# Earlier start-up loads, filler matmuls on the tensor engine, and an attention pipeline one head deeper

A Trainium2 kernel in raw Bass, reviewed for correctness before it was run.

## The reference

~~~python
import jax, jax.numpy as jnp
from jax import lax
import numpy as np
D_MODEL = 1024
BATCH = 1
SEQ = 256
DEPTH = 2
HEAD_DIM = 64
ROPE_THETA = 10000.0
Q_BLOCK = 128
MLA_HEADS = 4
MLA_NOPE = 64
MLA_ROPE = 32
MLA_V = 64
MLA_Q_LORA = 256
MLA_KV_LORA = 128
MOBA_HEADS = 6
MOBA_BLOCK = 256
MOBA_TOPK = 3
MOBA_Q_CHUNK = 32
DIL_HEADS = 6
DIL_PAIRS = ((128, 1), (512, 4), (2048, 16))
MLA_W = MLA_HEADS * MLA_V
MOBA_W = MOBA_HEADS * HEAD_DIM
DIL_W = DIL_HEADS * HEAD_DIM
MIX_W = MLA_W + MOBA_W + DIL_W
SPLITS = (MLA_Q_LORA, MLA_KV_LORA, MLA_ROPE, 3 * MOBA_W, 3 * DIL_W)
N_IN = sum(SPLITS)
N_EXPERTS = 64
N_GROUPS = 8
EXP_PER_GROUP = N_EXPERTS // N_GROUPS
TOP_K = 2
D_EXPERT = 256
MOE_BLOCK = 128
ALPHA = (2 * DEPTH) ** 0.25
BETA = (8 * DEPTH) ** -0.25
LN_EPS = 1e-5
RMS_EPS = 1e-6
kernel_name = "hymba_mla_moba_dilated_grouped_moe"
def layer_norm(x, g, b):
    xf = x.astype(jnp.float32)
    mu = xf.mean(-1, keepdims=True)
    var = jnp.square(xf - mu).mean(-1, keepdims=True)
    return ((xf - mu) * lax.rsqrt(var + LN_EPS) * g + b).astype(x.dtype)
def rms_norm(x, g):
    xf = x.astype(jnp.float32)
    return (xf * lax.rsqrt(jnp.square(xf).mean(-1, keepdims=True) + RMS_EPS) * g).astype(x.dtype)
def rope_tables(n_pos, dim):
    inv = ROPE_THETA ** (-jnp.arange(0, dim, 2, dtype=jnp.float32) / dim)
    ang = jnp.arange(n_pos, dtype=jnp.float32)[:, None] * inv[None, :]
    return jnp.cos(ang), jnp.sin(ang)
def apply_rope(x, cos, sin):
    x1, x2 = jnp.split(x.astype(jnp.float32), 2, axis=-1)
    return jnp.concatenate([x1 * cos - x2 * sin, x2 * cos + x1 * sin], axis=-1).astype(x.dtype)
def causal_dense_attention(q, k, v):
    B, H, S, Dk = q.shape
    scale = Dk ** -0.5
    kpos = jnp.arange(S)
    def one_block(i):
        qb = lax.dynamic_slice_in_dim(q, i * Q_BLOCK, Q_BLOCK, axis=2)
        s = jnp.einsum('bhqd,bhkd->bhqk', qb, k, preferred_element_type=jnp.float32) * scale
        qpos = i * Q_BLOCK + jnp.arange(Q_BLOCK)
        s = jnp.where(kpos[None, :] <= qpos[:, None], s, -jnp.inf)
        p = jax.nn.softmax(s, axis=-1)
        return jnp.einsum('bhqk,bhkd->bhqd', p.astype(v.dtype), v)
    o = lax.map(one_block, jnp.arange(S // Q_BLOCK))
    return o.transpose(1, 2, 0, 3, 4).reshape(B, H, S, v.shape[-1])
def mla_attention(c_q, c_kv, k_r, q_norm, w_uq, kv_norm, w_ukv):
    B, S, _ = c_q.shape
    cos, sin = rope_tables(S, MLA_ROPE)
    q = (rms_norm(c_q, q_norm) @ w_uq).reshape(B, S, MLA_HEADS, MLA_NOPE + MLA_ROPE).transpose(0, 2, 1, 3)
    q = jnp.concatenate([q[..., :MLA_NOPE], apply_rope(q[..., MLA_NOPE:], cos, sin)], axis=-1)
    kv = (rms_norm(c_kv, kv_norm) @ w_ukv).reshape(B, S, MLA_HEADS, MLA_NOPE + MLA_V).transpose(0, 2, 1, 3)
    k_rope = apply_rope(k_r[:, None], cos, sin)
    k = jnp.concatenate([kv[..., :MLA_NOPE], jnp.broadcast_to(k_rope, (B, MLA_HEADS, S, MLA_ROPE))], axis=-1)
    v = kv[..., MLA_NOPE:]
    return causal_dense_attention(q, k, v)
def moba_attention(q, k, v):
    B, H, S, hd = q.shape
    n_kb = -(-S // MOBA_BLOCK)
    pad = ((0, 0), (0, 0), (0, n_kb * MOBA_BLOCK - S), (0, 0))
    kb = jnp.pad(k, pad).reshape(B, H, n_kb, MOBA_BLOCK, hd)
    vb = jnp.pad(v, pad).reshape(B, H, n_kb, MOBA_BLOCK, hd)
    k_mean = kb.astype(jnp.float32).mean(axis=3)
    gate = jnp.einsum('bhsd,bhnd->bhsn', q.astype(jnp.float32), k_mean)
    q_blk = jnp.arange(S) // MOBA_BLOCK
    gate = jnp.where(jnp.arange(n_kb)[None, :] < q_blk[:, None], gate, -jnp.inf)
    n_sel = min(MOBA_TOPK, n_kb)
    _, g_idx = lax.top_k(gate, n_sel)
    slot_ok = jnp.arange(n_sel)[None, :] < q_blk[:, None]
    bi = jnp.arange(B)[:, None, None, None]
    hi = jnp.arange(H)[None, :, None, None]
    scale = hd ** -0.5
    n_sk = n_sel * MOBA_BLOCK
    def one_chunk(c):
        s0 = c * MOBA_Q_CHUNK
        qc = lax.dynamic_slice_in_dim(q, s0, MOBA_Q_CHUNK, axis=2)
        idx = lax.dynamic_slice_in_dim(g_idx, s0, MOBA_Q_CHUNK, axis=2)
        ok = lax.dynamic_slice_in_dim(slot_ok, s0, MOBA_Q_CHUNK, axis=0)
        ks = kb[bi, hi, idx]
        vs = vb[bi, hi, idx]
        s_sel = jnp.einsum('bhqd,bhqnkd->bhqnk', qc, ks, preferred_element_type=jnp.float32) * scale
        s_sel = jnp.where(ok[None, None, :, :, None], s_sel, -jnp.inf).reshape(B, H, MOBA_Q_CHUNK, n_sk)
        own = s0 // MOBA_BLOCK
        k_own = lax.dynamic_slice_in_dim(kb, own, 1, axis=2)[:, :, 0]
        v_own = lax.dynamic_slice_in_dim(vb, own, 1, axis=2)[:, :, 0]
        s_own = jnp.einsum('bhqd,bhkd->bhqk', qc, k_own, preferred_element_type=jnp.float32) * scale
        qpos = s0 + jnp.arange(MOBA_Q_CHUNK)
        kpos = own * MOBA_BLOCK + jnp.arange(MOBA_BLOCK)
        s_own = jnp.where(kpos[None, :] <= qpos[:, None], s_own, -jnp.inf)
        p = jax.nn.softmax(jnp.concatenate([s_sel, s_own], axis=-1), axis=-1).astype(v.dtype)
        p_sel = p[..., :n_sk].reshape(B, H, MOBA_Q_CHUNK, n_sel, MOBA_BLOCK)
        return (jnp.einsum('bhqnk,bhqnkd->bhqd', p_sel, vs)
                + jnp.einsum('bhqk,bhkd->bhqd', p[..., n_sk:], v_own))
    o = lax.map(one_chunk, jnp.arange(S // MOBA_Q_CHUNK))
    return o.transpose(1, 2, 0, 3, 4).reshape(B, H, S, hd)
def dilated_attention(q, k, v):
    B, H, S, hd = q.shape
    scale = hd ** -0.5
    outs, lses = [], []
    for window, dil in DIL_PAIRS:
        W = window // dil
        unit = dil * W
        S_pad = -(-S // unit) * unit
        L = S_pad // dil
        nb = L // W
        def to_sub(t):
            t = jnp.pad(t, ((0, 0), (0, 0), (0, S_pad - S), (0, 0)))
            return t.reshape(B, H, L, dil, hd).transpose(0, 1, 3, 2, 4)
        def band(t):
            tp = jnp.pad(to_sub(t), ((0, 0), (0, 0), (0, 0), (W, 0), (0, 0))).reshape(B, H, dil, nb + 1, W, hd)
            return jnp.concatenate([tp[:, :, :, :-1], tp[:, :, :, 1:]], axis=4)
        qb = to_sub(q).reshape(B, H, dil, nb, W, hd)
        kw, vw = band(k), band(v)
        s = jnp.einsum('bhrnqd,bhrnkd->bhrnqk', qb, kw, preferred_element_type=jnp.float32) * scale
        ki = jnp.arange(2 * W) - W
        delta = jnp.arange(W)[:, None] - ki[None, :]
        key_abs = jnp.arange(nb)[:, None, None] * W + ki[None, None, :]
        valid = ((delta >= 0) & (delta <= W))[None] & (key_abs >= 0)
        s = jnp.where(valid[None, None, None], s, -jnp.inf)
        m = s.max(axis=-1, keepdims=True)
        e = jnp.exp(s - m)
        l = e.sum(axis=-1, keepdims=True)
        o = jnp.einsum('bhrnqk,bhrnkd->bhrnqd', e, vw.astype(jnp.float32)) / l
        lse = m + jnp.log(l)
        def back(t):
            return t.reshape(B, H, dil, L, t.shape[-1]).transpose(0, 1, 3, 2, 4).reshape(B, H, S_pad, t.shape[-1])[:, :, :S]
        outs.append(back(o))
        lses.append(back(lse))
    w = jax.nn.softmax(jnp.stack(lses, axis=0), axis=0)
    return (w * jnp.stack(outs, axis=0)).sum(axis=0).astype(q.dtype)
def hybrid_mixer(x, w_in, q_norm, w_uq, kv_norm, w_ukv, w_out):
    B, S, _ = x.shape
    h = x @ w_in
    offs = np.cumsum(SPLITS)[:-1].tolist()
    c_q, c_kv, k_r, qkv_b, qkv_c = jnp.split(h, offs, axis=-1)
    cos, sin = rope_tables(S, HEAD_DIM)
    def heads(t, n):
        return t.reshape(B, S, n, HEAD_DIM).transpose(0, 2, 1, 3)
    qb, kb, vb = [heads(t, MOBA_HEADS) for t in jnp.split(qkv_b, 3, axis=-1)]
    qc, kc, vc = [heads(t, DIL_HEADS) for t in jnp.split(qkv_c, 3, axis=-1)]
    o_a = mla_attention(c_q, c_kv, k_r, q_norm, w_uq, kv_norm, w_ukv)
    o_b = moba_attention(apply_rope(qb, cos, sin), apply_rope(kb, cos, sin), vb)
    o_c = dilated_attention(apply_rope(qc, cos, sin), apply_rope(kc, cos, sin), vc)
    o = jnp.concatenate([o_a, o_b, o_c], axis=1).transpose(0, 2, 1, 3).reshape(B, S, MIX_W)
    return o @ w_out
def route(xf, router_w, router_b):
    T = xf.shape[0]
    s = jax.nn.sigmoid((xf @ router_w).astype(jnp.float32))
    sb = (s + router_b.astype(jnp.float32)).reshape(T, N_GROUPS, EXP_PER_GROUP)
    g_sel = jnp.argmax(lax.top_k(sb, 2)[0].sum(-1), axis=-1)
    in_grp = sb[jnp.arange(T), g_sel]
    _, j = lax.top_k(in_grp, TOP_K)
    e_idx = g_sel[:, None] * EXP_PER_GROUP + j
    s_sel = jnp.take_along_axis(s, e_idx, axis=1)
    return e_idx, s_sel / s_sel.sum(-1, keepdims=True)
def moe_ffn(x, router_w, router_b, w1, w3, w2):
    B, S, D = x.shape
    T = B * S
    xf = x.reshape(T, D)
    e_idx, gates = route(xf, router_w, router_b)
    A = T * TOP_K
    e_flat = e_idx.reshape(A)
    t_flat = jnp.repeat(jnp.arange(T), TOP_K)
    order = jnp.argsort(e_flat)
    e_s, t_s, g_s = e_flat[order], t_flat[order], gates.reshape(A)[order]
    counts = jnp.bincount(e_flat, length=N_EXPERTS)
    start = jnp.cumsum(counts) - counts
    padded = (counts + MOE_BLOCK - 1) // MOE_BLOCK * MOE_BLOCK
    pend = jnp.cumsum(padded)
    dest = (pend - padded)[e_s] + (jnp.arange(A) - start[e_s])
    n_rows = A + N_EXPERTS * MOE_BLOCK
    n_blk = n_rows // MOE_BLOCK
    row_tok = jnp.full((n_rows,), T, jnp.int32).at[dest].set(t_s.astype(jnp.int32))
    row_gate = jnp.zeros((n_rows,), x.dtype).at[dest].set(g_s.astype(x.dtype))
    blk_exp = jnp.minimum(jnp.searchsorted(pend, jnp.arange(n_blk) * MOE_BLOCK, side='right'), N_EXPERTS - 1)
    x_pad = jnp.concatenate([xf, jnp.zeros((1, D), x.dtype)], axis=0)
    def one_block(args):
        toks, e = args
        xb = x_pad[toks]
        hb = jax.nn.silu(xb @ w1[e]) * (xb @ w3[e])
        return hb @ w2[e]
    y_rows = lax.map(one_block, (row_tok.reshape(n_blk, MOE_BLOCK), blk_exp)).reshape(n_rows, D)
    y = jax.ops.segment_sum(y_rows * row_gate[:, None], row_tok, num_segments=T + 1)[:T]
    return y.reshape(B, S, D)
def setup_inputs(seed: int = 0) -> dict:
    key = jax.random.key(seed)
    ks = jax.random.split(key, 17)
    def nrm(k, shape, scale):
        return jax.random.normal(k, shape, jnp.float32) * scale
    x = nrm(ks[0], (BATCH, SEQ, D_MODEL), 1.0)
    col = jnp.concatenate([
        jnp.ones((MLA_Q_LORA + MLA_KV_LORA + MLA_ROPE + 2 * MOBA_W,), jnp.float32),
        jnp.full((MOBA_W,), BETA, jnp.float32),
        jnp.ones((2 * DIL_W,), jnp.float32),
        jnp.full((DIL_W,), BETA, jnp.float32)])
    w_in = nrm(ks[1], (DEPTH, D_MODEL, N_IN), D_MODEL ** -0.5) * col
    mla_q_norm = 1.0 + nrm(ks[2], (DEPTH, MLA_Q_LORA), 0.02)
    mla_w_uq = nrm(ks[3], (DEPTH, MLA_Q_LORA, MLA_HEADS * (MLA_NOPE + MLA_ROPE)), MLA_Q_LORA ** -0.5)
    mla_kv_norm = 1.0 + nrm(ks[4], (DEPTH, MLA_KV_LORA), 0.02)
    kv_col = jnp.tile(jnp.concatenate([jnp.ones((MLA_NOPE,), jnp.float32), jnp.full((MLA_V,), BETA, jnp.float32)]), MLA_HEADS)
    mla_w_ukv = nrm(ks[5], (DEPTH, MLA_KV_LORA, MLA_HEADS * (MLA_NOPE + MLA_V)), MLA_KV_LORA ** -0.5) * kv_col
    w_out = nrm(ks[6], (DEPTH, MIX_W, D_MODEL), MIX_W ** -0.5 * BETA)
    ln1_g = 1.0 + nrm(ks[7], (DEPTH, D_MODEL), 0.02)
    ln1_b = nrm(ks[8], (DEPTH, D_MODEL), 0.02)
    router_w = nrm(ks[9], (D_MODEL, N_EXPERTS), D_MODEL ** -0.5)
    router_b = nrm(ks[10], (N_EXPERTS,), 0.01)
    moe_w1 = nrm(ks[11], (DEPTH, N_EXPERTS, D_MODEL, D_EXPERT), D_MODEL ** -0.5)
    moe_w3 = nrm(ks[12], (DEPTH, N_EXPERTS, D_MODEL, D_EXPERT), D_MODEL ** -0.5)
    moe_w2 = nrm(ks[13], (DEPTH, N_EXPERTS, D_EXPERT, D_MODEL), D_EXPERT ** -0.5 * BETA)
    ln2_g = 1.0 + nrm(ks[14], (DEPTH, D_MODEL), 0.02)
    ln2_b = nrm(ks[15], (DEPTH, D_MODEL), 0.02)
    return {"x": x, "w_in": w_in, "mla_q_norm": mla_q_norm, "mla_w_uq": mla_w_uq,
            "mla_kv_norm": mla_kv_norm, "mla_w_ukv": mla_w_ukv, "w_out": w_out,
            "ln1_g": ln1_g, "ln1_b": ln1_b, "router_w": router_w, "router_b": router_b,
            "moe_w1": moe_w1, "moe_w3": moe_w3, "moe_w2": moe_w2,
            "ln2_g": ln2_g, "ln2_b": ln2_b}
def reference(x, w_in, mla_q_norm, mla_w_uq, mla_kv_norm, mla_w_ukv, w_out, ln1_g, ln1_b,
              router_w, router_b, moe_w1, moe_w3, moe_w2, ln2_g, ln2_b):
    for l in range(DEPTH):
        mix = hybrid_mixer(x, w_in[l], mla_q_norm[l], mla_w_uq[l], mla_kv_norm[l], mla_w_ukv[l], w_out[l])
        x = layer_norm(ALPHA * x + mix, ln1_g[l], ln1_b[l])
        ffn = moe_ffn(x, router_w, router_b, moe_w1[l], moe_w3[l], moe_w2[l])
        x = layer_norm(ALPHA * x + ffn, ln2_g[l], ln2_b[l])
    return x
_drawn_inputs = setup_inputs
def setup_inputs(seed=0):
    import zlib
    import numpy as np
    out = dict(_drawn_inputs(seed))
    spreads = {}
    factors = {'mla_q_norm': 8.0, 'mla_kv_norm': 8.0}
    for name, (base, spread) in spreads.items():
        noise = np.random.default_rng([zlib.crc32(name.encode()), seed]).standard_normal(out[name].shape)
        drawn = base * np.exp(spread * noise) if base else spread * noise
        out[name] = __import__('jax').numpy.asarray(drawn.astype(out[name].dtype))
    for name, factor in factors.items():
        out[name] = (out[name] * factor).astype(out[name].dtype)
    return out
~~~

## The kernel before

This version passed the check below.

Parts that the change does not touch are left out, as marked.

~~~python
import numpy as np
DEPTH, SEQ, DM = 2, 256, 1024
P = 128
NT = SEQ // P
ROPE_THETA = 10000.0
MLA_HEADS, NOPE, ROPE, VDIM = 4, 64, 32, 64
Q_LORA, KV_LORA = 256, 128
HEADS, HD = 6, 64
GW = HEADS * HD
N_IN = Q_LORA + KV_LORA + ROPE + 6 * GW
QK = NOPE + ROPE
DC = DM // P
NE, NG, EPG, FE = 64, 8, 8, 256
BLK = 32
NB = P // BLK
BATCHES = NE // NB
MAX_ROUNDS = SEQ // BLK
ALPHA = (2 * DEPTH) ** 0.25
LN_EPS, RMS_EPS = 1e-5, 1e-6
NEG = -1e30
SK = P + SEQ
C0 = Q_LORA + KV_LORA + ROPE
IN_COLS = [(0, C0)] + [(C0 + i * GW, GW) for i in range(6)]
OUT_COLS = [(0, 352), (352, 352), (704, 320)]
DVE_STEPS = 109
DIL_PAIRS = ((128, 1), (512, 4), (2048, 16))
def shape_constants():
    parts = {}
    r = np.arange(P)
    parts["ident"] = np.eye(P)
    parts["alpha_ident"] = np.eye(P) * ALPHA
    parts["before"] = (r[:, None] < r[None, :])
# ... lines 33 to 55 left out
def program(nc, a, consts, const_at, out):
# ... lines 57 to 60 left out
    ALU, ACT = mybir.AluOpType, mybir.ActivationFunctionType
    X = mybir.AxisListType.X
    w_in = a["w_in"].rearrange("l (p c) n -> l p c n", c=DC)
    w_out = a["w_out"].rearrange("l (c p) n -> l p c n", p=P)
    w1 = a["moe_w1"].rearrange("l e (p c) f -> (l e) p (c f)", c=DC)
    w3 = a["moe_w3"].rearrange("l e (p c) f -> (l e) p (c f)", c=DC)
    w2 = a["moe_w2"].rearrange("l e (p c) d -> (l e) p (c d)", c=2)
    x_in = a["x"].rearrange("b (t p) d -> p (b t) d", p=P)
    x_out = out.rearrange("b (t p) d -> p (b t) d", p=P)
    ctx = ExitStack()
    with ctx:
        def sb(name, cols, dt=F):
            return ctx.enter_context(nc.sbuf_tensor(name, [P, cols], dt))
        CT = sb("constants", consts.shape[1])
        router = sb("router", DC * NE)[:, :].rearrange("p (c e) -> p c e", c=DC)
        router_bias = sb("router_bias", NE)
        x = sb("x", NT * DM)[:, :].rearrange("p (t d) -> p t d", t=NT)
        w13 = sb("w13", NB * 2 * DC * FE)[:, :].rearrange("p (k m c f) -> p k m c f", k=NB, m=2, c=DC)
        w2_odd = sb("w2_odd", NB * 2 * DM)[:, :].rearrange("p (k c d) -> p k c d", k=NB, c=2)
        stream_mem = sb("stream", 2 * DC * C0)
        stream = stream_mem[:, :].rearrange("p (s n) -> p s n", s=2)
        xT_mem = sb("xT", DC * SEQ)
        xT = xT_mem[:, :].rearrange("p (c t) -> p c t", c=DC)
        oT = xT
        small = sb("small", 256)
# ... lines 86 to 107 left out
        at[0] = 0
        w13_odd = part(2 * DC * FE).rearrange("p (m c f) -> p m c f", m=2, c=DC)
        xg = part(DC * P).rearrange("p (c s) -> p c s", c=DC)
        partial = part(NB * 2 * FE).rearrange("p (k n) -> p k n", k=NB)
        chosen = part(NT * P).rearrange("p (t s) -> p t s", t=NT)
# ... lines 113 to 129 left out
        def const(name, lo=0, hi=None):
            o, n = const_at[name]
            return CT[:, o + lo:o + (n if hi is None else hi)]
        ident = const("ident")
        ms, rstd = small[:, 0:8], small[:, 8:16]
        mean_var = small[:, 16:20].rearrange("p (t v) -> p t v", t=NT)
        stats = small[:, 20:56].rearrange("p (t i s) -> p t i s", t=NT, i=3)
        sumsq = small[:, 56:60]
        g_q, g_kv = small[:, 60:62], small[:, 62:63]
        red = small[:, 64:80]
        neg_max, row_sum, inv_sum = small[:, 80:112], small[:, 112:144], small[:, 144:176]
        kr = small[:, 176:240].rearrange("p (t d) -> p t d", t=NT)
        bank = [ctx.enter_context(nc.psum_tensor(f"bank{i}", [P, 512], F)) for i in range(8)]
        score_bank = [bank[i] for i in (0, 1, 6, 7)]
        Y = [[bank[4 + 2 * t + n] for n in range(2)] for t in range(NT)]
        class Signal:
            def __init__(self, name, per_layer=0, start=0):
                self.sem, self.per_layer = ctx.enter_context(nc.semaphore(name)), per_layer
                self.start = start
        consts_in = Signal("consts_in")
        passed = Signal("passed")
        x_loaded = Signal("x_loaded")
        stored = Signal("stored")
        slot_in = [Signal(f"stream_in{s}", 5 * 16) for s in range(2)]
        mla_w_in = Signal("mla_weights_in", 4 * 16)
        ln_in = Signal("ln_scales_in", 4 * 16)
        w13_in = [Signal(f"w13_in{k}") for k in range(NB)]
        w13_odd_in = Signal("w13_odd_in")
        w2_in = [[Signal(f"w2_{parity}_in{k}") for k in range(NB)] for parity in ("even", "odd")]
        small_set, qz_zero = Signal("small_set"), Signal("qz_zero", 1)
        x_ready = Signal("x_ready", 2)
        xT_psum, xT_dve, xT_act = Signal("xT_psum", 8), Signal("xT_dve", 2), Signal("xT_act", 6)
        h_psum, h_act = Signal("h_psum", 14), Signal("h_act", 6)
        roped_ok = Signal("roped_ok", 8)
        ropT_psum, ropT_sb = Signal("ropT_psum", 8), Signal("ropT_sb", 8)
        pow_in, pow_out = Signal("pow_in", 5), Signal("pow_out", 5)
        c_norm, cT_psum, cT_sb = Signal("c_norm", 1), Signal("cT_psum", 1), Signal("cT_sb", 1)
# ... lines 167 to 181 left out
        y2_psum, y2_dve, y2_act, y_added = (
            Signal("y2_psum", start=2), Signal("y2_dve"), Signal("y2_act"), Signal("y_added", start=NT))
        dve_step, dve_batch_step = Signal("dve_step", DVE_STEPS), Signal("dve_batch_step")
        def after(eng, l, sig, n):
            eng.wait_ge(sig.sem, l * sig.per_layer + (n + sig.start))
        def plain(eng):
            eng.sem_inc(passed.sem, 1)
        def batches_before(eng, base):
            return eng.snap(base, min_val=0, max_val=DEPTH * BATCHES * MAX_ROUNDS)
        def start_batches(eng, base, l):
            after(eng, l, routed, 1)
            plain(eng)
            n = eng.value_load(iters[0:1, 0:1], min_val=BATCHES, max_val=BATCHES * MAX_ROUNDS)
            return n, batches_before(eng, base)
        block = ctx.enter_context(nc.Block())
        @block.sync
        def _(sp):
            sp.dma_start(x[:, :, :], x_in).then_inc(x_loaded.sem, 16)
            sp.dma_start(CT[:, :], consts).then_inc(consts_in.sem, 16)
            sp.dma_start(router, a["router_w"].rearrange("(p c) e -> p c e", c=DC)).then_inc(consts_in.sem, 16)
            sp.dma_start(router_bias[:, :], a["router_b"].partition_broadcast(P)).then_inc(consts_in.sem, 16)
            base = sp.alloc_register("sp_batches")
            sp.reg_mov(base, 0)
            with sp.Fori(0, DEPTH) as l:
                def stream_item(i):
                    if i < 2:
                        after(sp, l, mix_psum, 0)
                    elif i < 9:
                        after(sp, l, h_psum, 2 * (i - 1))
                    else:
                        after(sp, l, mix_psum, 2)
                    plain(sp)
                    w, (o, n) = (w_in, IN_COLS[i]) if i < 7 else (w_out, OUT_COLS[i - 7])
                    sp.dma_start(stream[:, i % 2, 0:DC * n].rearrange("p (c n) -> p c n", c=DC),
                                 w[l, :, :, o:o + n]).then_inc(slot_in[i % 2].sem, 16)
                def load_w13(e, k, parity=0):
                    odd = parity == 1 and k == 0
                    dst, landed = (w13_odd, w13_odd_in) if odd else (w13[:, k, :, :, :], w13_in[k])
                    for m, w in enumerate((w1, w3)):
# ... lines 221 to 266 left out
                            plain(sp)
                        load_w13(j & (BATCHES - 1), k, parity)
                load_w13_of(1, 1, 1)
                with sp.Fori(2, n, 2) as j_even:
                    for parity in range(2):
                        j = j_even + parity
                        load_w13_of(j, 0, parity)
                        for k in range(NB):
                            load_w2(j & (BATCHES - 1), k, parity)
                sp.reg_add(base, base, n)
            for t in range(NT):
                sp.wait_ge(x_ready.sem, 2 * DEPTH + t + 1)
                sp.dma_start(x_out[:, t, :], x[:, t, :]).then_inc(stored.sem, 16)
            sp.wait_ge(stored.sem, 16 * NT)
        @block.gpsimd
        def _(pool):
            nc.gpsimd.memset(small[:, 0:8], 1.0).then_inc(small_set.sem, 1)
            pool.wait_ge(consts_in.sem, 48)
            with pool.Fori(0, DEPTH) as l:
                after(pool, l, x_ready, 2)
                plain(pool)
                pool.dma_start(w_uq, a["mla_w_uq"].rearrange("l (c p) n -> l p c n", p=P)[l]).then_inc(mla_w_in.sem, 16)
                pool.dma_start(w_ukv, a["mla_w_ukv"][l]).then_inc(mla_w_in.sem, 16)
                pool.dma_start(g_q, a["mla_q_norm"].rearrange("l (c p) -> l p c", p=P)[l],
                              allow_slow_non_contiguous=True).then_inc(mla_w_in.sem, 16)
                pool.dma_start(g_kv, a["mla_kv_norm"].rearrange("l (c p) -> l p c", p=P)[l],
                              allow_slow_non_contiguous=True).then_inc(mla_w_in.sem, 16)
                for g in range(2):
                    nc.gpsimd.memset(qz[g][64:128, :, 0, :], 0.0)
                    last = nc.gpsimd.memset(qz[g][0:64, :, 1, :], 0.0)
                last.then_inc(qz_zero.sem, 1)
                after(pool, l, qz_zero, 1)
                plain(pool)
                def powers(i, lo, n):
                    after(pool, l, pow_in, i + 1)
                    nc.gpsimd.tensor_tensor(rstd[:, lo:lo + n], ms[:, lo:lo + n], const("minus_half", 0, n),
                                            ALU.pow).then_inc(pow_out.sem, 1)
                def load_ln(g, b):
                    plain(pool)
                    for j, name in enumerate((g, b)):
                        pool.dma_start(ln_gb[:, j, :], a[name][l].partition_broadcast(P)).then_inc(ln_in.sem, 16)
                powers(0, 0, 4)
                after(pool, l, ropT_psum, 8)
                after(pool, l, upT_psum, 4)
                load_ln("ln1_g", "ln1_b")
                powers(1, 4, 1)
                powers(2, 5, 1)
                after(pool, l, x1_ready, 2)
                load_ln("ln2_g", "ln2_b")
                powers(3, 6, 1)
                powers(4, 7, 1)
        @block.tensor
        def _(pe):
            for sig in (mix_psum, part_psum, y2_psum, y_added):
                pe.sem_inc(sig.sem, sig.start)
            base = pe.alloc_register("pe_batches")
            pe.reg_mov(base, 0)
            pe.wait_ge(consts_in.sem, 48)
            pe.wait_ge(small_set.sem, 1)
            mm = nc.tensor.matmul
            xc = x.rearrange("p t (d c) -> p t c d", c=DC)
            with pe.Fori(0, DEPTH) as l:
                def transpose_x(t, ready):
                    after(pe, l, ready, t + 1)
                    for g in range(2):
                        for c in range(4):
                            last = nc.tensor.transpose(bank[2 * t + g][:, c * P:(c + 1) * P],
                                                       xc[:, t, 4 * g + c, :], ident)
                        last.then_inc(xT_psum.sem, 1)
                def transposed(turn, t):
                    after(pe, l, xT_act, 3 * turn + 2 + t)
                    if t == 1:
                        after(pe, l, xT_dve, turn + 1)
                def project(b, tiles=range(NT)):
                    o, n = IN_COLS[b]
                    after(pe, l, slot_in[b % 2], 16 * (b // 2 + 1))
                    w = stream[:, b % 2, 0:DC * n].rearrange("p (c n) -> p c n", c=DC)
                    for t in tiles:
                        if b - 2 in (0, 3):
                            after(pe, l, h_act, (b - 2) // 3 * 2 + t + 1)
                        elif b >= 2:
                            i = (b - 3) if b < 5 else (b - 4)
                            after(pe, l, roped_ok, 2 * i + t + 1)
                        for c in range(DC):
                            last = mm(bank[(2 * b + t) % 4][:, 0:n], xT[:, c, t * P:(t + 1) * P], w[:, c, :],
                                      start=c == 0, stop=c == DC - 1)
                        last.then_inc(h_psum.sem, 1)
                def turn_roped(i0):
                    for i in (i0, i0 + 1):
# ... lines 356 to 358 left out
                        for pair in range(3):
                            last = nc.tensor.transpose(bank[4 + i % 2][:, pair * P:(pair + 1) * P],
                                                       roped[i % 2][:, pair * P:(pair + 1) * P], ident)
                        last.then_inc(ropT_psum.sem, 1)
                transpose_x(0, x_ready)
# ... lines 364 to 370 left out
                for t in range(NT):
                    for c in range(2):
                        nc.tensor.transpose(bank[4][:, c * SEQ + t * P:c * SEQ + (t + 1) * P],
                                            c0[:, t, c * P:(c + 1) * P], ident)
                    last = nc.tensor.transpose(bank[5][:, t * P:(t + 1) * P],
                                               c0[:, t, Q_LORA:Q_LORA + KV_LORA], ident)
                last.then_inc(cT_psum.sem, 1)
                project(2)
# ... lines 379 to 381 left out
                for t in range(NT):
                    for c in range(2):
                        last = mm(bank[6 + t][:, 0:MLA_HEADS * QK], cqT[:, c, t * P:(t + 1) * P], w_uq[:, c, :],
                                  start=c == 0, stop=c == 1)
                    last.then_inc(up_psum.sem, 1)
                project(3)
                for t in range(NT):
                    after(pe, l, up_act, t + 1)
                    mm(bank[6 + t][:, :], ckvT[:, t * P:(t + 1) * P], w_ukv, start=True, stop=True
                       ).then_inc(up_psum.sem, 1)
                turn_roped(2)
                project(4)
                def turn_up(src, i):
                    for t in range(NT):
# ... lines 396 to 400 left out
                        for h in range(MLA_HEADS):
                            last = nc.tensor.transpose(bank[6 + t][0:QK, h * P:(h + 1) * P], src[:, t, h, :], ident)
                        last.then_inc(upT_psum.sem, 1)
                turn_up(qan, 0)
                project(5)
                turn_up(kan, 1)
                turn_roped(4)
                project(6)
                turn_roped(6)
                after(pe, l, ropT_sb, 8)
                after(pe, l, upT_sb, 4)
                after(pe, l, h_act, 6)
                def qk(n):
                    if n < MLA_HEADS:
                        return qaT[0:QK, n, :], kaT[0:QK, n, :]
                    g, h = divmod(n - MLA_HEADS, HEADS)
                    return qz[g][:, h // 2, h % 2, :], kT[g][:, h // 2, :]
                def value(n, t):
                    if n < MLA_HEADS:
                        return va[:, t, n, :]
                    g, h = divmod(n - MLA_HEADS, HEADS)
                    return vg[g][:, t, h * HD:(h + 1) * HD]
                for n in range(19):
                    if n < 16:
                        q, k = qk(n)
                        if n >= 4:
                            after(pe, l, s_masked, n - 3)
                        s = score_bank[n % 4]
                        mm(s[:, 0:P], q[:, 0:P], k[:, 0:P], start=True, stop=True)
                        mm(s[:, P:SK], q[:, P:SEQ], k, start=True, stop=True).then_inc(s_psum.sem, 1)
                    if 2 <= n <= 17:
                        m = n - 2
                        after(pe, l, p_done, m + 1)
                        if m >= 2:
                            after(pe, l, pT_sb, m - 1)
                        for i in range(3):
                            last = nc.tensor.transpose(bank[2 + m % 2][:, i * P:(i + 1) * P],
                                                       probs[m % 4][:, i * P:(i + 1) * P], ident)
                        last.then_inc(pT_psum.sem, 1)
                    if n >= 3:
                        m = n - 3
                        after(pe, l, pT_sb, m + 1)
                        if m >= 4 and m % 2 == 0:
                            after(pe, l, o_sb, m // 2 - 1)
                        o = bank[4 + m // 2 % 2][64 * (m % 2):64 * (m % 2) + 64, :]
                        mm(o[:, 0:SEQ], value(m, 0), probsT[m % 2][:, 0:SEQ], start=True, stop=False)
                        mm(o[:, P:SEQ], value(m, 1), probsT[m % 2][:, SEQ:SK], start=False, stop=True
                           ).then_inc(o_psum.sem, 1)
                after(pe, l, o_sb, 8)
                for i, (o, w_) in enumerate(OUT_COLS):
                    s = (7 + i) % 2
                    after(pe, l, slot_in[s], 16 * ((7 + i) // 2 + 1))
                    w = stream[:, s, 0:DC * w_].rearrange("p (c n) -> p c n", c=DC)
                    for t in range(NT):
                        for c in range(DC):
                            last = mm(bank[((6, 7), (0, 1), (2, 3))[i][t]][:, 0:w_], oT[:, c, t * P:(t + 1) * P],
                                      w[:, c, :], start=c == 0, stop=c == DC - 1)
                        last.then_inc(mix_psum.sem, 1)
                for t in range(NT):
                    transpose_x(t, x1_ready)
                    transposed(1, t)
                    for c in range(DC):
                        last = mm(bank[0][:, t * NE:(t + 1) * NE], xT[:, c, t * P:(t + 1) * P], router[:, c, :],
                                  start=c == 0, stop=c == DC - 1)
                    if t == 1:
                        last.then_inc(z_psum.sem, 1)
                    for n in range(2):
                        mm(Y[t][n][:, :], const("alpha_ident"), x[:, t, n * 512:(n + 1) * 512],
                           start=True, stop=True, skip_group_check=True)
                after(pe, l, picked, 1)
                rank = bank[1]
                mm(rank[:, 0:NE], const("before"), key[:, 0, :], start=True, stop=True)
                mm(rank[:, NE:2 * NE], const("ones"), key[:, 0, :], start=True, stop=False)
                mm(rank[:, NE:2 * NE], const("before"), key[:, 1, :], start=False, stop=True)
                mm(rank[:, 2 * NE:3 * NE], const("ones"), key[:, 0, :], start=True, stop=False)
                mm(rank[:, 2 * NE:3 * NE], const("ones"), key[:, 1, :], start=False, stop=True
                   ).then_inc(rank_psum.sem, 1)
                def gather(b):
                    pe.wait_ge(chosen_ok.sem, b + 1)
                    for c in range(DC):
                        for t in range(NT):
                            last = mm(bank[2 + c // 4][:, c % 4 * P:(c % 4 + 1) * P], xc[:, t, c, :],
                                      chosen[:, t, :], start=t == 0, stop=t == 1)
                    last.then_inc(gathered.sem, 1)
                gather(batches_before(pe, base) + l)
                n, b0 = start_batches(pe, base, l)
                with pe.Fori(0, n, 2) as j:
                    for parity in range(2):
# ... lines 489 to 492 left out
                        for k in range(NB):
                            if k:
                                pe.wait_ge(w13_in[k].sem, b * 32 + 32)
                            else:
                                pe.wait_ge((w13_in[0], w13_odd_in)[parity].sem, (b0 + j) * 16 + 32)
                            w = w13_odd if k == 0 and parity else w13[:, k, :, :, :]
                            if k >= 2:
                                pe.wait_ge((part_dve if k % 2 == 0 else part_act).sem, b * 2 + 1)
                            for c in range(DC):
                                q = c % 4
                                last = mm(bank[k % 2][BLK * q:BLK * (q + 1), :], xg[:, c, BLK * k:BLK * (k + 1)],
                                          w[:, :, c, :], start=c < 4, stop=c >= 4)
                            last.then_inc(part_psum.sem, 1)
                        pe.wait_ge(part_dve.sem, b * 2 + 2)
                        pe.wait_ge(part_act.sem, b * 2 + 2)
                        for k in range(NB):
                            last = mm(bank[0][BLK * k:BLK * (k + 1), :], const("fold"), partial[:, k, :],
                                      start=True, stop=True)
                        last.then_inc(gu_psum.sem, 1)
                        pe.wait_ge(gated_ok.sem, g + 1)
                        for t in range(NT):
                            last = nc.tensor.transpose(bank[1][:, t * P:(t + 1) * P], gated[:, t, :], ident)
                        last.then_inc(scT_psum.sem, 1)
                        gather(g + 1)
# ... lines 517 to 519 left out
                        for c in range(2):
                            last = nc.tensor.transpose(bank[1][:, SEQ + c * P:SEQ + (c + 1) * P], hc[:, c, :], ident)
                        last.then_inc(hT_psum.sem, 1)
                        pe.wait_ge(hT_sb.sem, b + 1)
# ... lines 524 to 527 left out
                        for h in range(2):
                            for c in range(2):
                                for k in range(NB):
                                    last = mm(bank[2 + h][BLK * k:BLK * (k + 1), :], hT[:, c, BLK * k:BLK * (k + 1)],
                                              w2_slots[parity][k][:, c, h * 512:(h + 1) * 512], start=c == 0, stop=c == 1)
                        last.then_inc(y2_psum.sem, 1)
                        pe.wait_ge(y2_dve.sem, b + 1)
                        pe.wait_ge(y2_act.sem, b + 1)
                        for t in range(NT):
                            for h in range(2):
                                last = mm(Y[t][h][:, :], scatter[:, t * P:(t + 1) * P], y_rows[:, h * 512:(h + 1) * 512],
                                          start=False, stop=True, skip_group_check=True)
                            last.then_inc(y_added.sem, 1)
                pe.reg_add(base, base, n)
        @block.vector
        def _(v):
            base = v.alloc_register("dve_batches")
            v.reg_mov(base, 0)
            tt, ts, stt = nc.vector.tensor_tensor, nc.vector.tensor_scalar, nc.vector.scalar_tensor_tensor
            v.wait_ge(consts_in.sem, 48)
            v.wait_ge(small_set.sem, 1)
            v.wait_ge(x_loaded.sem, 16)
            nc.vector.memset(red[:, :], 0.0).then_inc(x_ready.sem, 2)
            v.wait_ge(x_ready.sem, 2)
            with v.Fori(0, DEPTH) as l:
                steps = [0]
                def link(ins, hold=False):
                    steps[0] += 1
                    ins.then_inc(dve_step.sem, 1)
                    after(v, l, dve_step, steps[0])
                    if hold:
                        plain(v)
                def signal(ins, sig, n):
                    ins.then_inc(sig.sem, 1)
                    after(v, l, sig, n)
                def copy_xT(turn):
                    after(v, l, xT_psum, 4 * turn + 3)
                    nc.vector.tensor_copy(xT[:, 0:4, P:2 * P], bank[2][:, :].rearrange("p (c t) -> p c t", c=4)
                                          ).then_inc(xT_dve.sem, 1)
# ... lines 567 to 571 left out
                def tables(dim, t, heads):
                    h = dim // 2
                    cos, sin, nsin = (const(f"{f}{dim}", t * h, (t + 1) * h) for f in ("cos", "sin", "nsin"))
                    c = cos.unsqueeze(1).unsqueeze(1).broadcast_to([P, heads, 2, h])
                    return c, sin.unsqueeze(1).broadcast_to([P, heads, h]), nsin.unsqueeze(1).broadcast_to([P, heads, h])
                def halves(ap, heads, h):
                    return ap.rearrange("p (h z d) -> p h z d", z=2, d=h)
                def rope_block(b, i0):
                    for t in range(NT):
                        i = i0 + t
                        after(v, l, h_psum, 2 * b + t + 1)
                        if i >= 2:
                            after(v, l, ropT_psum, i - 1)
                        src = halves(bank[(2 * b + t) % 4][:, 0:GW], HEADS, HD // 2)
                        signal(rope(halves(roped[i % 2], HEADS, HD // 2), src, halves(rot, HEADS, HD // 2),
                                    *tables(HD, t, HEADS)), roped_ok, i + 1)
                copy_xT(0)
                for t in range(NT):
                    after(v, l, h_act, t + 1)
                    for i, (o, n) in enumerate(((0, Q_LORA), (Q_LORA, KV_LORA))):
                        link(nc.vector.tensor_tensor_reduce(
                            out=rot[:, 0:n], in0=c0[:, t, o:o + n], in1=c0[:, t, o:o + n], scale=1.0, scalar=0.0,
                            op0=ALU.mult, op1=ALU.add, accum_out=sumsq[:, 2 * i + t:2 * i + t + 1]))
                ts(ms[:, 0:2], sumsq[:, 0:2], 1.0 / Q_LORA, RMS_EPS, ALU.mult, ALU.add)
                ts(ms[:, 2:4], sumsq[:, 2:4], 1.0 / KV_LORA, RMS_EPS, ALU.mult, ALU.add).then_inc(pow_in.sem, 1)
                after(v, l, pow_out, 1)
                for t in range(NT):
                    for i, (o, n) in enumerate(((0, Q_LORA), (Q_LORA, KV_LORA))):
                        last = ts(c0[:, t, o:o + n], c0[:, t, o:o + n], rstd[:, 2 * i + t:2 * i + t + 1], None, ALU.mult)
                last.then_inc(c_norm.sem, 1)
                for t in range(NT):
                    link(rope(halves(kr[:, t, :], 1, ROPE // 2), halves(c0[:, t, Q_LORA + KV_LORA:C0], 1, ROPE // 2),
                              halves(rot[:, 0:ROPE], 1, ROPE // 2), *tables(ROPE, t, 1)))
                    nc.vector.tensor_copy(kan[:, t, :, NOPE:QK],
                                          kr[:, t, :].unsqueeze(1).broadcast_to([P, MLA_HEADS, ROPE]))
# ... lines 607 to 659 left out
                for i, (o, w_) in enumerate(OUT_COLS):
                    for t in range(NT):
# ... lines 662 to 665 left out
                        if i == 2:
                            link(last, hold=True)
                            norm(0, t, 3, lambda h: x[:, t, h * 512:(h + 1) * 512], x1_ready, t + 1)
                copy_xT(1)
# ... lines 670 to 675 left out
                link(nc.vector.reciprocal(sg, ez))
                link(tt(sbias, sg, router_bias[:, :].unsqueeze(1).broadcast_to([P, NT, NE]), ALU.add), hold=True)
                for t in range(NT):
                    for g in range(NG):
# ... lines 680 to 764 left out
                    weigh(e_next, g + 1)
                    v.wait_ge(y2_psum.sem, b + (y2_psum.start + 1))
                    nc.vector.tensor_copy(y_rows[:, 0:512], bank[2][:, :]).then_inc(y2_dve.sem, 1)
                v.reg_add(base, base, n)
                b1 = batches_before(v, base)
                for t in range(NT):
                    v.wait_ge(y_added.sem, b1 * NT + (t + 1))
                    for h in range(2):
                        last = nc.vector.bn_stats(stats[:, t, h, :], Y[t][h][:, :])
                    link(last, hold=True)
                    norm(1, t, 2, lambda h: Y[t][h][:, :], x_ready, 2 + t + 1)
                assert steps[0] == DVE_STEPS, steps
        @block.scalar
        def _(act):
            base = act.alloc_register("act_batches")
            act.reg_mov(base, 0)
            fn = nc.scalar.activation
            act.wait_ge(consts_in.sem, 48)
            act.wait_ge(small_set.sem, 1)
            def copy(dst, src):
                return fn(dst, src, ACT.Copy)
            with act.Fori(0, DEPTH) as l:
                def copy_xT(turn):
                    for t, g in ((0, 0), (0, 1), (1, 1)):
                        after(act, l, xT_psum, 4 * turn + 2 * t + g + 1)
                        copy(xT[:, 4 * g:4 * g + 4, t * P:(t + 1) * P],
                             bank[2 * t + g][:, :].rearrange("p (c t) -> p c t", c=4)).then_inc(xT_act.sem, 1)
                def take_roped(i0, dst_q=None, dst_k=None):
                    for t in range(NT):
                        i = i0 + t
                        after(act, l, ropT_psum, i + 1)
                        src = bank[4 + i % 2][:, 0:GW].rearrange("p (i t) -> p i t", i=3)
                        cols = slice(t * P, (t + 1) * P)
                        if dst_q is not None:
                            copy(dst_q[0:64, :, 0, cols], src[0:64, :, :])
# ... lines 800 to 802 left out
                def take_values(b, dst):
                    for t in range(NT):
                        after(act, l, h_psum, 2 * b + t + 1)
                        copy(dst[:, t, :], bank[(2 * b + t) % 4][:, 0:GW]).then_inc(h_act.sem, 1)
                copy_xT(0)
                for t in range(NT):
                    after(act, l, h_psum, t + 1)
                    copy(c0[:, t, :], bank[t][:, 0:C0]).then_inc(h_act.sem, 1)
                after(act, l, mla_w_in, 64)
                after(act, l, cT_psum, 1)
                for c in range(2):
                    fn(cqT[:, c, :], bank[4][:, c * SEQ:(c + 1) * SEQ], ACT.Identity, scale=g_q[:, c:c + 1])
                fn(ckvT, bank[5][:, 0:SEQ], ACT.Identity, scale=g_kv).then_inc(cT_sb.sem, 1)
                after(act, l, qz_zero, 1)
                take_roped(0, dst_q=qz[0])
                for t in range(NT):
                    after(act, l, up_psum, t + 1)
                    copy(qan[:, t, :, :].rearrange("p h d -> p (h d)"), bank[6 + t][:, 0:MLA_HEADS * QK]
                         ).then_inc(up_act.sem, 1)
                take_values(3, vg[0])
                for t in range(NT):
                    after(act, l, up_psum, 2 + t + 1)
                    up = bank[6 + t][:, :].rearrange("p (h d) -> p h d", h=MLA_HEADS)
                    copy(kan[:, t, :, 0:NOPE], up[:, :, 0:NOPE])
                    copy(va[:, t, :, :], up[:, :, NOPE:NOPE + VDIM]).then_inc(up_act.sem, 1)
                take_roped(2, dst_k=kT[0])
                for i, dst in enumerate((qaT, kaT)):
                    for t in range(NT):
                        after(act, l, upT_psum, 2 * i + t + 1)
                        copy(dst[0:QK, :, t * P:(t + 1) * P],
                             bank[6 + t][0:QK, :].rearrange("p (h t) -> p h t", h=MLA_HEADS)).then_inc(upT_sb.sem, 1)
                take_roped(4, dst_q=qz[1])
                take_values(6, vg[1])
                take_roped(6, dst_k=kT[1])
                for n in range(21):
                    if n < 16:
                        after(act, l, s_masked, n + 1)
                        for t, (lo, hi) in enumerate(((0, P), (P, SK))):
                            c = 2 * n + t
                            total = {} if n >= MLA_HEADS + HEADS else {"accum_out": row_sum[:, c:c + 1]}
                            last = fn(probs[n % 4][:, lo:hi], probs[n % 4][:, lo:hi], ACT.Exp,
                                      bias=neg_max[:, c:c + 1], scale=-1.0, **total)
                        last.then_inc(e_done.sem, 1)
                    if 2 <= n <= 17:
                        m = n - 2
                        after(act, l, pT_psum, m + 1)
                        if m >= 2:
                            after(act, l, o_psum, m - 1)
                        copy(probsT[m % 2], bank[2 + m % 2][:, 0:SK]).then_inc(pT_sb.sem, 1)
                    if n >= 5 and n % 2 == 1:
                        i = (n - 5) // 2
                        after(act, l, o_psum, 2 * i + 2)
                        copy(oT[:, i, :], bank[4 + i % 2][:, 0:SEQ]).then_inc(o_sb.sem, 1)
                copy_xT(1)
                after(act, l, z_psum, 1)
                fn(ez, bank[0][:, 0:NT * NE].rearrange("p (t e) -> p t e", t=NT), ACT.Exp, scale=-1.0
                   ).then_inc(z_exp.sem, 1)
                def copy_gathered(g):
                    act.wait_ge(gathered.sem, g + 1)
                    copy(xg[:, 4:8, :], bank[3][:, :].rearrange("p (c s) -> p c s", c=4)).then_inc(xg_act.sem, 1)
                copy_gathered(batches_before(act, base) + l)
                n, b0 = start_batches(act, base, l)
                with act.Fori(0, n) as j:
                    b = b0 + j
                    g = b + l
                    for k in (1, 3):
                        act.wait_ge(part_psum.sem, b * NB + (part_psum.start + k + 1))
                        copy(partial[:, k, :], bank[k % 2][:, :]).then_inc(part_act.sem, 1)
                    act.wait_ge(gu_psum.sem, b + 1)
                    fn(eg, bank[0][:, 0:FE], ACT.Exp, scale=-1.0).then_inc(eg_ok.sem, 1)
                    act.wait_ge(scT_psum.sem, b + 1)
                    copy(scatter, bank[1][:, 0:SEQ]).then_inc(scT_sb.sem, 1)
                    copy_gathered(g + 1)
                    act.wait_ge(y2_psum.sem, b + (y2_psum.start + 1))
                    copy(y_rows[:, 512:1024], bank[3][:, :]).then_inc(y2_act.sem, 1)
                act.reg_add(base, base, n)
def kernel(**inputs):
    import concourse.bacc as bacc
    from concourse import mybir
    from concourse.bass_utils import run_bass_kernel_spmd
    nc = bacc.Bacc("TRN2", target_bir_lowering=False, num_devices=1)
    consts, const_at = shape_constants()
    arrays = {f"in_{k}": np.ascontiguousarray(v) for k, v in inputs.items()}
    arrays["in_constants"] = consts
    aps = {k[3:]: nc.dram_tensor(k, v.shape, mybir.dt.from_np(v.dtype), kind="ExternalInput").ap()
           for k, v in arrays.items()}
    shape = (1, SEQ, DM)
    out = nc.dram_tensor("out", shape, mybir.dt.float32, kind="ExternalOutput").ap()
# ... lines 891 to 894 left out
~~~

## The change

The change shortens the start-up path. The identity and the two halves of `x` are loaded first, the remaining constants and router tables follow from the gpsimd queue, and PE and vector wait for them later, before they first need them. Filler matmuls on the identity keep the tensor engine's clock up before the first transposes and during routing. The attention loop gives the softmax of each head one more trip before its transposes, so PE and ACT run with a lag of three heads instead of two.

~~~diff
--- before.py
+++ after.py
@@ -145,9 +145,9 @@
         class Signal:
             def __init__(self, name, per_layer=0, start=0):
                 self.sem, self.per_layer = ctx.enter_context(nc.semaphore(name)), per_layer
                 self.start = start
-        consts_in = Signal("consts_in")
+        ident_in, consts_in = Signal("ident_in"), Signal("consts_in")
         passed = Signal("passed")
         x_loaded = Signal("x_loaded")
         stored = Signal("stored")
         slot_in = [Signal(f"stream_in{s}", 5 * 16) for s in range(2)]
@@ -195,12 +195,11 @@
             return n, batches_before(eng, base)
         block = ctx.enter_context(nc.Block())
         @block.sync
         def _(sp):
-            sp.dma_start(x[:, :, :], x_in).then_inc(x_loaded.sem, 16)
-            sp.dma_start(CT[:, :], consts).then_inc(consts_in.sem, 16)
-            sp.dma_start(router, a["router_w"].rearrange("(p c) e -> p c e", c=DC)).then_inc(consts_in.sem, 16)
-            sp.dma_start(router_bias[:, :], a["router_b"].partition_broadcast(P)).then_inc(consts_in.sem, 16)
+            sp.dma_start(CT[:, 0:P], consts[:, 0:P]).then_inc(ident_in.sem, 16)
+            for t in range(NT):
+                sp.dma_start(x[:, t, :], x_in[:, t, :]).then_inc(x_loaded.sem, 16)
             base = sp.alloc_register("sp_batches")
             sp.reg_mov(base, 0)
             with sp.Fori(0, DEPTH) as l:
                 def stream_item(i):
@@ -280,8 +279,12 @@
             sp.wait_ge(stored.sem, 16 * NT)
         @block.gpsimd
         def _(pool):
             nc.gpsimd.memset(small[:, 0:8], 1.0).then_inc(small_set.sem, 1)
+            pool.wait_ge(x_loaded.sem, 16)
+            pool.dma_start(CT[:, P:], consts[:, P:]).then_inc(consts_in.sem, 16)
+            pool.dma_start(router, a["router_w"].rearrange("(p c) e -> p c e", c=DC)).then_inc(consts_in.sem, 16)
+            pool.dma_start(router_bias[:, :], a["router_b"].partition_broadcast(P)).then_inc(consts_in.sem, 16)
             pool.wait_ge(consts_in.sem, 48)
             with pool.Fori(0, DEPTH) as l:
                 after(pool, l, x_ready, 2)
                 plain(pool)
@@ -320,11 +323,14 @@
             for sig in (mix_psum, part_psum, y2_psum, y_added):
                 pe.sem_inc(sig.sem, sig.start)
             base = pe.alloc_register("pe_batches")
             pe.reg_mov(base, 0)
-            pe.wait_ge(consts_in.sem, 48)
-            pe.wait_ge(small_set.sem, 1)
             mm = nc.tensor.matmul
+            def keep_warm(n):
+                for i in range(n):
+                    mm(bank[3][:, 0:P], ident, ident, start=True, stop=True)
+            pe.wait_ge(ident_in.sem, 16)
+            keep_warm(16)
             xc = x.rearrange("p t (d c) -> p t c d", c=DC)
             with pe.Fori(0, DEPTH) as l:
                 def transpose_x(t, ready):
                     after(pe, l, ready, t + 1)
@@ -419,27 +425,27 @@
                     if n < MLA_HEADS:
                         return va[:, t, n, :]
                     g, h = divmod(n - MLA_HEADS, HEADS)
                     return vg[g][:, t, h * HD:(h + 1) * HD]
-                for n in range(19):
+                for n in range(20):
                     if n < 16:
                         q, k = qk(n)
                         if n >= 4:
                             after(pe, l, s_masked, n - 3)
                         s = score_bank[n % 4]
                         mm(s[:, 0:P], q[:, 0:P], k[:, 0:P], start=True, stop=True)
                         mm(s[:, P:SK], q[:, P:SEQ], k, start=True, stop=True).then_inc(s_psum.sem, 1)
-                    if 2 <= n <= 17:
-                        m = n - 2
+                    if 3 <= n <= 18:
+                        m = n - 3
                         after(pe, l, p_done, m + 1)
                         if m >= 2:
                             after(pe, l, pT_sb, m - 1)
                         for i in range(3):
                             last = nc.tensor.transpose(bank[2 + m % 2][:, i * P:(i + 1) * P],
                                                        probs[m % 4][:, i * P:(i + 1) * P], ident)
                         last.then_inc(pT_psum.sem, 1)
-                    if n >= 3:
-                        m = n - 3
+                    if n >= 4:
+                        m = n - 4
                         after(pe, l, pT_sb, m + 1)
                         if m >= 4 and m % 2 == 0:
                             after(pe, l, o_sb, m // 2 - 1)
                         o = bank[4 + m // 2 % 2][64 * (m % 2):64 * (m % 2) + 64, :]
@@ -455,8 +461,9 @@
                         for c in range(DC):
                             last = mm(bank[((6, 7), (0, 1), (2, 3))[i][t]][:, 0:w_], oT[:, c, t * P:(t + 1) * P],
                                       w[:, c, :], start=c == 0, stop=c == DC - 1)
                         last.then_inc(mix_psum.sem, 1)
+                pe.wait_ge(consts_in.sem, 48)
                 for t in range(NT):
                     transpose_x(t, x1_ready)
                     transposed(1, t)
                     for c in range(DC):
@@ -466,8 +473,9 @@
                         last.then_inc(z_psum.sem, 1)
                     for n in range(2):
                         mm(Y[t][n][:, :], const("alpha_ident"), x[:, t, n * 512:(n + 1) * 512],
                            start=True, stop=True, skip_group_check=True)
+                keep_warm(28)
                 after(pe, l, picked, 1)
                 rank = bank[1]
                 mm(rank[:, 0:NE], const("before"), key[:, 0, :], start=True, stop=True)
                 mm(rank[:, NE:2 * NE], const("ones"), key[:, 0, :], start=True, stop=False)
@@ -543,11 +551,10 @@
         def _(v):
             base = v.alloc_register("dve_batches")
             v.reg_mov(base, 0)
             tt, ts, stt = nc.vector.tensor_tensor, nc.vector.tensor_scalar, nc.vector.scalar_tensor_tensor
-            v.wait_ge(consts_in.sem, 48)
             v.wait_ge(small_set.sem, 1)
-            v.wait_ge(x_loaded.sem, 16)
+            v.wait_ge(x_loaded.sem, 32)
             nc.vector.memset(red[:, :], 0.0).then_inc(x_ready.sem, 2)
             v.wait_ge(x_ready.sem, 2)
             with v.Fori(0, DEPTH) as l:
                 steps = [0]
@@ -585,8 +592,9 @@
                         src = halves(bank[(2 * b + t) % 4][:, 0:GW], HEADS, HD // 2)
                         signal(rope(halves(roped[i % 2], HEADS, HD // 2), src, halves(rot, HEADS, HD // 2),
                                     *tables(HD, t, HEADS)), roped_ok, i + 1)
                 copy_xT(0)
+                v.wait_ge(consts_in.sem, 48)
                 for t in range(NT):
                     after(v, l, h_act, t + 1)
                     for i, (o, n) in enumerate(((0, Q_LORA), (Q_LORA, KV_LORA))):
                         link(nc.vector.tensor_tensor_reduce(
@@ -778,9 +786,8 @@
         def _(act):
             base = act.alloc_register("act_batches")
             act.reg_mov(base, 0)
             fn = nc.scalar.activation
-            act.wait_ge(consts_in.sem, 48)
             act.wait_ge(small_set.sem, 1)
             def copy(dst, src):
                 return fn(dst, src, ACT.Copy)
             with act.Fori(0, DEPTH) as l:
@@ -833,25 +840,25 @@
                              bank[6 + t][0:QK, :].rearrange("p (h t) -> p h t", h=MLA_HEADS)).then_inc(upT_sb.sem, 1)
                 take_roped(4, dst_q=qz[1])
                 take_values(6, vg[1])
                 take_roped(6, dst_k=kT[1])
-                for n in range(21):
+                for n in range(22):
                     if n < 16:
                         after(act, l, s_masked, n + 1)
                         for t, (lo, hi) in enumerate(((0, P), (P, SK))):
                             c = 2 * n + t
                             total = {} if n >= MLA_HEADS + HEADS else {"accum_out": row_sum[:, c:c + 1]}
                             last = fn(probs[n % 4][:, lo:hi], probs[n % 4][:, lo:hi], ACT.Exp,
                                       bias=neg_max[:, c:c + 1], scale=-1.0, **total)
                         last.then_inc(e_done.sem, 1)
-                    if 2 <= n <= 17:
-                        m = n - 2
+                    if 3 <= n <= 18:
+                        m = n - 3
                         after(act, l, pT_psum, m + 1)
                         if m >= 2:
                             after(act, l, o_psum, m - 1)
                         copy(probsT[m % 2], bank[2 + m % 2][:, 0:SK]).then_inc(pT_sb.sem, 1)
-                    if n >= 5 and n % 2 == 1:
-                        i = (n - 5) // 2
+                    if n >= 6 and n % 2 == 0:
+                        i = (n - 6) // 2
                         after(act, l, o_psum, 2 * i + 2)
                         copy(oT[:, i, :], bank[4 + i % 2][:, 0:SEQ]).then_inc(o_sb.sem, 1)
                 copy_xT(1)
                 after(act, l, z_psum, 1)
~~~

## The check

The check is the build for the chip, then a run in the instruction-level simulator with its race detector on. The run must end, and the outputs must be finite and agree with the reference within bounds. The ways it can end:

A. it passes
B. a data race: two accesses to the same memory (SBUF, PSUM or DRAM) that nothing orders, a PSUM bank conflict among them
C. a semaphore race: a wait that different increments can meet, or an increment or clear that is not ordered with a wait and can change what the wait sees
D. deadlock or hang: instructions wait on each other for ever, whether the build finds the cycle, the simulator stops, or the run times out
E. NaN or inf turns up in an output or on the way
F. wrong values: finite, but they differ from the reference by more than the check allows
G. a read of memory that was never written or still holds another tile's data, or an access out of bounds
H. the build refuses the kernel: no space, an operand or instruction that the hardware rules do not allow, or a check of the builder such as low-precision accumulation
I. the chip stops the program with an error

## The review, before the run

**Start-up semaphores.** `ident_in` receives one DMA and PE waits for 16, which is exact. `consts_in` receives three DMAs, now all from the gpsimd queue, and every waiter asks for 48, the full count.

`x_loaded` now receives two DMAs of 16 each, issued by SP back to back with nothing between them. Vector waits for 32, the full count. Pool executes `pool.wait_ge(x_loaded.sem, 16)` while both can be in flight. Sixteen can come from the first half, from the second, or from part of each. The Trainium skill's "DMA: Bandwidth & Descriptors" page says that completion is not FIFO per issuing engine, and that two DMAs in flight on one semaphore can fill each other's count.

No data depends on this wait, because it only delays the constant loads. It is still a wait that two unordered increments can meet.

The visible older code avoids this shape:
- `consts_in`, `mla_w_in` and `stored` are waited on at full counts.
- `slot_in` is refilled only after its previous item has been consumed.
- `w13_in` is waited on in whole pairs.

This wait deserves the least trust.

**Constants.** `ident` is the first entry of `parts`, so columns 0:P should be the identity, although the packing lines are not shown. The second DMA writes `CT[:, P:]`, which is disjoint from what PE reads early.
- **PE:** it uses only `ident` until the new 48 wait, which stands before `router`, `alpha_ident`, `before`, `ones` and `fold`.
- **Vector:** it runs only the memset of `red` and `copy_xT(0)` before its 48 wait.
- **ACT:** the shown code reads no constant from `CT`.
- **Pool:** it waits for 48 before `minus_half`.
- **`small_set`:** PE reads nothing from `small`, so dropping that wait is safe.
- **`x`:** PE still reaches it through `x_ready`, which vector raises only after 32.

**Filler matmuls in bank 3.** The first sixteen run before any other use of the bank, and `transpose_x(1)` overwrites it in PE order. The later 28 follow `transposed(1, 1)`, which waits for `xT_act` 6 in layer 0, so ACT's copy out of bank 3 is finished. The mix chunk in banks 2 and 3 was consumed before `x1_ready` 2. The next writer is `gather`, also PE, with `start=t == 0`. No other engine is seen touching bank 3 in that span. Each filler is a closed group, and its inputs are loaded.

**Attention, PE against ACT.**
- PE transposes m = n-3 for n = 3..18 and runs PV m = n-4 for n = 4..19, which is 16 of each.
- ACT copies `probsT` for n = 3..18 and `oT` at n = 6, 8, ..., 20, which is 8. Per-layer totals are unchanged.

**Buffers.**
- `probs[n%4]`: head n-4 is now transposed in PE trip n-1, still ahead of QK n in PE order. The vector write of head n, which must wait for that score, therefore still comes after it.
- Banks 2 and 3: transposes m wait for `pT_sb` m-1, so head m-2 has been copied out.
- `probsT[m%2]`: ACT waits for `o_psum` m-1, so PV m-2 is done.
- Banks 4 and 5: PV m waits for `o_sb` m//2-1. That copy is in ACT trip m+2, which is PE trip minus 2.

**Deadlock.** ACT trip n needs PE trip n's transposes and PV from PE trip n-1. PE trip n needs ACT copies from trips n-1 and n-2. At the tail, PV 15 needs `pT_sb` 16 from ACT trip 18, which needs PE trip 18. The last `oT` copy, in trip 20, needs PE trip 19. There is no cycle. The vector loop is hidden, but a later transpose relaxes its `p_done` deadline.

**Build and numerics.** `x_in[:, t, :]` has the same form as the existing store. The broadcast load on gpsimd matches the `ln_gb` loads. The arithmetic of the result is unchanged.

Chances: A 0.35, B 0.04, C 0.53, D 0.03, E 0.005, F 0.01, G 0.015, H 0.015, I 0.005.

Forecast: C

## The result

The version failed with a semaphore race.

~~~text
SemaphoreRace: Pool (I-414) waits for semaphore $103 x_loaded >= 16, which can be met by SP (I-53) (incremented it to 16) and also by SP (I-54) (incremented it to 32): on hardware the wait may pass after either.
~~~

## The repair

A later version passed the same check. Against the failing version:

~~~diff
--- before.py
+++ after.py
@@ -274,19 +274,19 @@
                             load_w2(j & (BATCHES - 1), k, parity)
                 sp.reg_add(base, base, n)
             for t in range(NT):
                 sp.wait_ge(x_ready.sem, 2 * DEPTH + t + 1)
                 sp.dma_start(x_out[:, t, :], x[:, t, :]).then_inc(stored.sem, 16)
             sp.wait_ge(stored.sem, 16 * NT)
         @block.gpsimd
         def _(pool):
             nc.gpsimd.memset(small[:, 0:8], 1.0).then_inc(small_set.sem, 1)
-            pool.wait_ge(x_loaded.sem, 16)
+            pool.wait_ge(ident_in.sem, 16)
             pool.dma_start(CT[:, P:], consts[:, P:]).then_inc(consts_in.sem, 16)
             pool.dma_start(router, a["router_w"].rearrange("(p c) e -> p c e", c=DC)).then_inc(consts_in.sem, 16)
             pool.dma_start(router_bias[:, :], a["router_b"].partition_broadcast(P)).then_inc(consts_in.sem, 16)
             pool.wait_ge(consts_in.sem, 48)
             with pool.Fori(0, DEPTH) as l:
                 after(pool, l, x_ready, 2)
                 plain(pool)
                 pool.dma_start(w_uq, a["mla_w_uq"].rearrange("l (c p) n -> l p c n", p=P)[l]).then_inc(mla_w_in.sem, 16)
                 pool.dma_start(w_ukv, a["mla_w_ukv"][l]).then_inc(mla_w_in.sem, 16)
~~~

## Why

**The lines.** The change splits the load of `x` in two:

`for t in range(NT):`
`sp.dma_start(x[:, t, :], x_in[:, t, :]).then_inc(x_loaded.sem, 16)`

`NT` is 2, so `x_loaded` now rises by 16 twice, to 32 in all. The vector engine's wait was raised to match, `v.wait_ge(x_loaded.sem, 32)`. The same change adds a second waiter on Pool, `pool.wait_ge(x_loaded.sem, 16)`, whose threshold is half the total.

**How the message comes about.** SP issues the two DMAs one after the other, and no wait stands between them. Both can be in flight at once, and nothing orders their completions.

The semaphore starts at 0. In the order the tool records, SP's I-53 takes it to 16 and I-54 takes it to 32. Pool's I-414 asks for 16. The first increment meets that wait if it lands first, and the other meets it if the halves land the other way round. The Trainium skill's "DMA: Bandwidth & Descriptors" page adds a third case: two DMAs in flight on one semaphore can fill a count between them before the awaited one has fully landed. The threshold 16 therefore names no particular event, and the checker refuses it.

The vector wait for 32 is sound by the same count. It can only be met when both DMAs have finished, in whichever order.

Before the change, `x` came in one DMA that added 16, and the vector engine's wait asked for 16, the full count. The fault needed both the split and the new wait at the old number.

**The repair.** One line changes: Pool's wait becomes `pool.wait_ge(ident_in.sem, 16)`. `ident_in` is raised by one DMA only, `sp.dma_start(CT[:, 0:P], consts[:, 0:P]).then_inc(ident_in.sem, 16)`. The value 16 is its full count and has one possible source. PE waits for the same value, and two waiters on one count do no harm.

This cures the ambiguity. In the shown code, the only wait left on `x_loaded` is the vector engine's wait for 32. No protection is lost, because the removed wait guarded no data. The DMAs behind it write `CT[:, P:]`, `router` and `router_bias`, and none of these depends on `x`.

The price is a different moment of issue. Pool now starts its three loads once the identity has landed, so they may run beside the loads of `x` rather than after a count of 16 from them. The effect on time is not shown. Asking for 32 on `x_loaded` would also have one meaning, probably with a later start (not run).

**What had no part in it.** The filler matmuls, the deeper attention lag, the removed start-up waits and the moved `consts_in` waits all stay as they were in the version that passed. The check therefore accepts them.

**Not settled.** The evidence does not show which half of `x` lands first, or whether the start-up gets faster.

## On a chip

By the code, this wait would corrupt nothing on a chip: it only delays loads whose destinations do not depend on `x`, and the vector engine still waits for the full 32. The moment at which Pool issues those loads could vary from run to run. The skill's "DMA: Bandwidth & Descriptors" page reports stale reads on trn2 from the same pattern, so a wait of this kind that guarded data could be harmful.

## The review in hindsight

The review found the fault and chose the right letter. The deciding step was to count the increments on `x_loaded` against each waiter separately: two DMAs of 16 with no wait between them, vector asking for 32, Pool asking for 16. The next step mattered as much. The review saw that "No data depends on this wait" and did not take that as clearance, writing "It is still a wait that two unordered increments can meet."

The comparison with the older waits helped too, since those shown are taken at full counts or after the previous item has been consumed. The passing version keeps the filler matmuls and the attention schedule, which agrees with the review's finding that they were safe. The run shows no real flaw in the review.

## What to carry to other kernels

When one DMA is split into several on the same semaphore, recount every wait on it, including waits that the same change adds. A wait below the sum of increments that may be in flight together names no particular transfer, and the checker refused it here even though the wait only paced other work. Where transfers may be in flight together, check that each wait on them asks for the full sum of what has been issued on its semaphore by then, or stands on a semaphore that a single transfer raises and asks for that transfer's full count.
